# A change to a kernel

A Trainium2 kernel in Tile. Each change is traced through the code before it is run; then its result is given, and at the end why.

## The inputs

From the reference program:

~~~python
D_MODEL = 1024
BATCH = 1
SEQ = 512
DEPTH = 1
DEC_BATCH = 8
DEC_SEQ = 1
PAST_LEN = 4096
PAGE_SIZE = 128
GM_WIDTH = D_MODEL
GM_GROUPS = 4
GM_GROUP_DIM = GM_WIDTH // GM_GROUPS
GM_CHUNK = 128
RET_HEADS = 4
RET_DK = D_MODEL // RET_HEADS
RET_DV = 2 * RET_DK
RET_QK = RET_HEADS * RET_DK
RET_V = RET_HEADS * RET_DV
RET_CHUNK = 128
ROPE_BASE = 10000.0
D_FF = 4 * D_MODEL
EPS = 1e-6
IN_WIDTH = 2 * GM_WIDTH + 2 * RET_QK + 2 * RET_V + 2 * D_MODEL
SPLITS = [GM_WIDTH, 2 * GM_WIDTH, 2 * GM_WIDTH + RET_QK, 2 * GM_WIDTH + 2 * RET_QK,
          2 * GM_WIDTH + 2 * RET_QK + RET_V, 2 * GM_WIDTH + 2 * RET_QK + 2 * RET_V]
kernel_name = "hybrid_gmlp_retention_decoder_step"
_first_inputs = setup_inputs
_narrow_inputs = setup_inputs
~~~

The reference program's inputs, by name, type and shape:

~~~text
x_prompt: float32 [1, 512, 1024]
x_sample: float32 [8, 1, 1024]
state_ret: float32 [1, 8, 4, 256, 512]
norm_mix_g: float32 [1, 1024]
w_in: float32 [1, 1024, 10240]
b_gate: float32 [1, 2048]
gm_ln_g: float32 [1, 1024]
gm_ln_b: float32 [1, 1024]
gm_w_s: float32 [1, 4, 128, 128]
gm_b_s: float32 [1, 4, 128]
w_proj_gm: float32 [1, 1024, 1024]
w_proj_ret: float32 [1, 2048, 1024]
w_out: float32 [1, 1024, 1024]
norm_ffn_g: float32 [1, 1024]
w_up: float32 [1, 1024, 4096]
w_down: float32 [1, 4096, 1024]
norm_final_g: float32 [1024]
~~~

## The kernel

This version passes the check below. Parts that the changes do not touch are left out, as marked.

~~~python
from contextlib import ExitStack
import numpy as np
import concourse.bass as bass
import concourse.tile as tile
from concourse import mybir
from concourse._compat import with_exitstack
F32 = mybir.dt.float32
R = mybir.dt.float32r
AF = mybir.ActivationFunctionType
ALU = mybir.AluOpType
PSUM = bass.MemoryType.PSUM
DRAM = bass.MemoryType.DRAM
P = 128
DM = 1024
SEQ = 512
NS = 8
HC = 260
NH = 4
DK = 256
DV = 512
FF = 4096
EPS = 1e-6
PAST = 4096
N_WARM = 22
LA = 4
PRODS = ("1", "2", "4", "6", "5", "7", "3")
STEPS = ((4, 1, 1, 1), (2, 2, 2, 1), (2, 2, 3, 0))
PLAIN = (("a", 0, 0), ("b", 0, 128), ("c", 4, 0), ("d", 4, 128))
WHERE = {**{q: (k, c) for q, k, c in PLAIN}, "1": (0, 0), "2": (4, 0), "4": (4, 128), "7": ("s", 0), "5": ("s", 1), "6": ("s", 2), "3": ("s", 3)}
OPERAND = {"1": 0, "2": 2, "3": 3, "5": 4, "7": 5, "6": 6, "4": 7}
NC = 8
GAPS = ((7, 7, 1, 12, 9), (7, 4, 5, 3, 4), (7, 3, 3, 5, 11), (8, 5, 14, 4, 7))
U0, V0, Q0, K0, VR0, GR0, GA0, GB0 = 0, 1024, 2048, 3072, 4096, 6144, 8192, 9216
def f32(ap):
    return ap.bitcast(F32)
def ffn_order():
# ... lines 37 to 40 left out
    for c in range(1, NC):
        for i in range(2):
            b = 2 * c + i
            p, d = [("u", b, q) for q in PRODS], [("d", c - 1, 4 * i + n) for n in range(4)]
            for n, k in enumerate(STEPS[0 if b == 2 else 2 if b == 2 * NC - 1 else 1]):
                yield from p[:k]
                del p[:k]
# ... lines 48 to 50 left out
def ccols(c):
    return c // 2, (c % 2) * 128
@with_exitstack
def trunk_kernel(ctx: ExitStack, tc: tile.TileContext, t: dict, o: dict):
    nc = tc.nc
    V, S, PE, G = nc.vector, nc.scalar, nc.tensor, nc.gpsimd
    gam = [1.0 - 2.0 ** (-5.0 - h) for h in range(NH)]
    base = ctx.enter_context(tc.tile_pool(name="base", bufs=1))
    ps_mm = ctx.enter_context(tc.tile_pool(name="ps_mm", bufs=2, space=PSUM))
    psx = ExitStack()
    ps_s = psx.enter_context(tc.tile_pool(name="ps_s", bufs=1, space=PSUM))
    ps_x = psx.enter_context(tc.tile_pool(name="ps_x", bufs=2, space=PSUM))
    dram = ctx.enter_context(tc.tile_pool(name="dram", bufs=1, space=DRAM))
    h1_d = dram.tile([8, P, 2 * HC], F32, name="h1_d")
    gb_d = dram.tile([8, P, 2 * HC], F32, name="gb_d")
    row_d = [dram.tile([NS, 1024], F32, name=f"row_d{h}") for h in range(NH)]
    w_in = t["w_in"][0]
    tasks, done = [], set()
    def advance(T):
        try:
            w = next(T[0])
            T[1] = 1 if w is None else w
            return True
        except StopIteration:
            return False
    def spawn(g, now=True):
        T = [g, 1]
        if not now or advance(T):
            tasks.append(T)
    def micro():
        for T in list(tasks):
            if isinstance(T[1], int):
                T[1] -= 1
                if T[1] > 0:
                    continue
            elif not T[1]():
                continue
            if not advance(T):
                tasks.remove(T)
    def has(*keys):
        return lambda: all(k in done for k in keys)
    def until(*keys):
        n = 0
        while not has(*keys)():
            micro()
            n += 1
            assert n < 2000, [k for k in keys if k not in done]
    blocks, halves, sums_of = [], [], set()
    def add_block(src, uses):
        blocks.append(src)
        halves.extend((len(blocks) - 1, k0, c0, label) for label, k0, c0 in uses)
    def add_run(w, c, n, label, i0=0):
        for i in range(0, n, 2):
            add_block(w[:, c + 128 * i:c + 128 * (i + 2)],
                      [(f"{label}{i0 + i + j}", 4 * kh, 128 * j) for j in range(2) for kh in range(2)])
    def add_pb(h):
        for i in range(2):
            add_block(t["w_proj_ret"][0][DV * h:DV * (h + 1), 512 * i:512 * (i + 1)],
                      [(f"pb{h}_{4 * i + j}", 0, 128 * j) for j in range(4)])
    def build_stream():
# ... lines 111 to 113 left out
        for i in range(0, 8, 4):
            add_run(w_in, GA0 + 128 * i, 4, "ga", i)
            add_run(t["w_proj_gm"][0], 128 * i, 4, "pa", i)
        for h in range(NH):
            add_run(w_in, K0 + DK * h, 2, f"k{h}_")
            add_run(w_in, Q0 + DK * h, 2, f"q{h}_")
# ... lines 120 to 124 left out
        add_run(w_in, GB0, 8, "gb")
        add_pb(NH - 1)
        add_run(t["w_out"][0], 0, 8, "wo")
        where = {}
        for kind, b, q in ffn_order():
            if kind == "u":
# ... lines 131 to 135 left out
                halves.append((where[kind, b], *WHERE[q], f"up{b}_{q}"))
            else:
                if (kind, b, q // 4) not in where:
                    where[kind, b, q // 4] = len(blocks)
# ... lines 140 to 142 left out
    raw_t, wt, sum_t = {}, {}, {}
    reads = [len({"s1", "s2", "s3", "s4"}) if b in sums_of else 0 for b in range(len(blocks))]
    for b, k0, _, _ in halves:
        reads[b] += k0 != "s"
# ... lines 147 to 151 left out
    def load_to(n, need=0):
        while st["part"] < min(n, 4 * len(blocks)):
# ... lines 154 to 156 left out
            if part == 0:
# ... lines 158 to 160 left out
                raw_t[i] = base.tile([P, kt, src.shape[1]], F32, tag="raw", bufs=3, name="raw")
# ... lines 162 to 164 left out
    def sums(b):
# ... lines 166 to 168 left out
        raw = raw_t[b]
        q11, q12, q21, q22 = (raw[:, k:k + 4, c:c + 128] for c in (0, 128) for k in (0, 4))
        z = sum_t[b] = st["spool"].tile([P, 4, 4, 128], F32, tag="sums", name="sums")
# ... lines 172 to 177 left out
    def split(i):
# ... lines 179 to 183 left out
        pool, bufs = st["wpool"](i)
        wh = pool.tile([P, 4, 128], R, tag="wh", bufs=bufs, name="wh")
        wl = pool.tile([P, 4, 128], R, tag="wl", bufs=bufs, name="wl")
        if k0 == "s":
            yield has(("sum", b, c0))
            src = sum_t[b][:, c0]
        else:
            src = raw_t[b][:, k0:k0 + 4, c0:c0 + 128]
        S.activation(out=wh, in_=src, func=AF.Copy)
# ... lines 193 to 197 left out
    def split_to(n):
        while st["split"] <= min(n, len(halves) - 1):
            spawn(split(st["split"]))
            st["split"] += 1
    def take(label):
        i = st["use"]
        assert halves[i][3] == label, (halves[i], label)
        split_to(i + LA)
        b, j = halves[i][0], nth[i]
        load_to(4 * (b + 2) + (-(-4 * j // (count[b] - 1)) if j else 0))
        while i not in wt:
            micro()
        st["use"] += 1
        return wt.pop(i)
    def prod(ps, w2, j, k, x2, hhs, first, last):
        (wh, wl), (xh_, xl_) = w2, x2
        for q, (w, x) in enumerate(((wh, xh_), (wh, xl_), (wl, xh_))):
            for hh in hhs:
                PE.matmul(ps[:, hh, :HC], lhsT=w[:, j, :], rhs=x[:, k, hh, :],
                          start=(first and q == 0), stop=(last and q == 2))
    def half(ps, label, x2, k0, first, last, need=None):
        w2 = take(label)
        for j in range(4):
            micro()
            if need is not None:
                until((need, k0 + j))
            prod(ps, w2, j, k0 + j, x2, (0, 1), first and j == 0, last and j == 3)
    def mm_tile():
        return ps_mm.tile([P, 2, 512], F32, tag="mm", name="mm")
    def x_tile():
        return ps_x.tile([P, 4, 128], F32, tag="x", name="xps")
    def item(label, x2, need=None, ps=None):
        ps = mm_tile() if ps is None else ps
        half(ps, label, x2, 0, True, False, need)
        half(ps, label, x2, 4, False, True, need)
        return ps
    def tmp():
        return base.tile([P, 2, HC], F32, tag="tmp", bufs=4, name="tmp")
    def tmp4():
        r = base.tile([P, 2 * HC], F32, tag="m4", bufs=2, name="tmp4")
        return r[:, :512].rearrange("p (a b) -> p a b", a=4)
    def hilo(oh, ol, src):
        S.activation(out=oh, in_=src, func=AF.Copy)
        yield
        V.tensor_tensor(out=ol, in0=src, in1=f32(oh), op=ALU.subtract)
    def flat(z):
        return z.rearrange("p h c -> p (h c)")
    def hs8(z):
        return z.rearrange("p (h s) -> p h s", h=2)
    def halves_of(pt):
        return pt.rearrange("p (h a) b -> p h (a b)", h=2)
    gm = ExitStack()
    xp = ExitStack()
    xpool = xp.enter_context(tc.tile_pool(name="xpool", bufs=1, side="right"))
    gpool = gm.enter_context(tc.tile_pool(name="gpool", bufs=1))
    ident = base.tile([P, P], F32, name="ident")
    xT = gpool.tile([P, 8, 2, HC], F32, tag="gu", name="xT")
    vec = base.tile([P, 40], F32, name="vec")
    src0 = blocks[0].rearrange("(k p) c -> p k c", p=P)
    raw0 = raw_t[0] = base.tile([P, 8, 256], F32, tag="raw", bufs=3, name="raw")
    st["part"] = 4
    def x_in(a, b):
        nc.sync.dma_start(out=xT[:, a:b], in_=t["xT"][:, a:b])
    def w_in0(a, b):
        nc.sync.dma_start(out=raw0[:, a:b], in_=src0[:, a:b])
# ... lines 263 to 274 left out
    ones = base.tile([P, P], F32, name="ones")
    V.memset(ones, 1.0)
    warm = ones.bitcast(mybir.dt.bfloat16)
    neghalf = base.tile([P, 8], F32, name="neghalf")
    G.memset(neghalf, -0.5)
    S.activation(out=neghalf, in_=neghalf, func=AF.Copy)
    ps_w = ps_s.tile([P, 2, 512], F32, tag="st", name="ps_w")
    for i in range(N_WARM):
        PE.matmul(ps_w[:, i % 2, :256], lhsT=warm[:, :P], rhs=warm, start=True, stop=True)
    xh = xpool.tile([P, 8, 2, HC], R, name="xh")
    xl = xpool.tile([P, 8, 2, HC], R, name="xl")
    X = (xh, xl)
    fw = [(base.tile([P, 4, 128], R, tag="wh", bufs=LA + 1, name="wh"),
           base.tile([P, 4, 128], R, tag="wl", bufs=LA + 1, name="wl")) for _ in range(4)]
    st["split"] = st["use"] = 4
    reads[0] = 0
    def first_split(k0, n):
        for j in range(2):
            wh, wl = fw[2 * (k0 // 4) + j]
            ks = slice(k0 % 4, k0 % 4 + n)
            src = raw0[:, k0:k0 + n, 128 * j:128 * (j + 1)]
            S.activation(out=wh[:, ks], in_=src, func=AF.Copy)
            V.tensor_tensor(out=wl[:, ks], in0=src, in1=f32(wh[:, ks]), op=ALU.subtract)
    for k in range(8):
        if k in (2, 4):
            first_split(k, 4 if k == 4 else 2)
        S.activation(out=xh[:, k], in_=xT[:, k], func=AF.Copy, scale=g_mix[:, k:k + 1])
        V.scalar_tensor_tensor(out=xl[:, k], in0=xT[:, k], scalar=g_mix[:, k:k + 1], in1=f32(xh[:, k]),
# ... lines 303 to 305 left out
    cbig = base.tile([P, 544], F32, name="cbig")
    nc.scalar.dma_start(out=cbig, in_=t["c_tab"])
    mask = cbig[:, 0:512].rearrange("p (h i) -> p h i", h=NH)
    kd = cbig[:, 512:528].rearrange("p (h c) -> p h c", h=NH)
    og = cbig[:, 528:532]
    og2 = cbig[:, 532:536]
    sel = base.tile([P, 8], R, name="sel")
    cosr = xpool.tile([P, 2, HC], F32, name="cosr")
    sinr = xpool.tile([P, 2, HC], F32, name="sinr")
    nc.scalar.dma_start(out=cosr, in_=t["c_cos"])
    nc.scalar.dma_start(out=sinr, in_=t["c_sin"])
    def rsqrt_mean(dst, src, scale, n=P):
        V.tensor_scalar(out=dst, in0=src, scalar1=scale, scalar2=EPS, op0=ALU.mult, op1=ALU.add)
        G.tensor_tensor(out=dst, in0=dst, in1=neghalf[:n, :dst.shape[-1]], op=ALU.pow)
    def bcast_rows(rs, out, lag, banks):
        dg = base.tile([P, 2 * HC], F32, tag="m4", bufs=2, name="dg")
# ... lines 322 to 332 left out
    rb = base.tile([P, 2, HC], F32, tag="rb", name="rb")
    def x_banks():
        return [x_tile().rearrange("p a b -> p (a b)") for _ in range(2)]
    rst = base.tile([P, 5], F32, name="rst")
    def token_rsqrt(pool, sq, key, lag, banks):
        rs = rst
        sqs = pool.tile([P, 8], F32, name="sqs")
        V.memset(rs, 1.0)
# ... lines 341 to 354 left out
    def x_norm():
        sq = gpool.tile([P, 2, HC], F32, tag="sw", name="xsq")
        for k in range(8):
            z = sq if k == 0 else tmp()
            S.activation(out=z, in_=xT[:, k], func=AF.Square)
            if k:
# ... lines 361 to 366 left out
        S.activation(out=sel, in_=cbig[:, 536:544], func=AF.Copy)
        V.tensor_tensor(out=kd, in0=kd, in1=rst[:, 0:4].unsqueeze(1).to_broadcast([P, NH, 4]), op=ALU.mult)
    def scaled(ps):
        z = tmp()
        V.tensor_tensor(out=z, in0=ps[:, :, :HC], in1=rb, op=ALU.mult)
        return z
    smpv = gpool.tile([P, 8, 8], F32, name="smpv")
    lng = gpool.tile([P, DM], F32, name="lng")
    lnb = gpool.tile([P, DM], F32, name="lnb")
    bsb = gpool.tile([P, 4, 128], F32, name="bsb")
    w00 = gpool.tile([P, 4], F32, name="w00")
    ws2 = gpool.tile([P, 4, 2, 128], R, name="ws2")
    GM = {}
    def ws_prep():
# ... lines 381 to 386 left out
        wsn = flat(gpool.tile([P, 2, HC], F32, tag="sw", name="wsn"))[:, :512].rearrange("p (g i) -> p g i", g=4)
# ... lines 388 to 395 left out
    def v_task(m, ps):
        if m < 2:
            z = gpool.tile([P, 2, 2, HC], F32, tag="xg", bufs=2, name="vraw")[:, 0]
            S.copy(out=z, in_=ps[:, :, :HC])
        yield has("rb")
        if m == 0:
            GM["vtok"] = gpool.tile([P, 4, DM], F32, tag="vtok", name="vtok")
        if m < 2:
            V.tensor_tensor(out=z, in0=z, in1=rb, op=ALU.mult)
        else:
            z = scaled(ps)
        yield
        S.activation(out=z, in_=z, func=AF.Gelu_apprx_tanh)
        yield 3
        V.tensor_copy(out=hs8(smpv[:, m, :]), in_=z[:, :, 256:HC])
        pt = x_tile()
        for c in range(4):
            hh, off = ccols(c)
            PE.transpose(pt[:, c, :], z[:, hh, off:off + 128], ident)
        yield
        (S.copy if m % 2 else V.tensor_copy)(out=GM["vtok"][:, :, 128 * m:128 * (m + 1)], in_=pt)
        done.add(("v", m))
    spawn(x_norm(), now=False)
    ps0, ps1 = mm_tile(), mm_tile()
    for k in range(8):
        micro()
        for m, ps in ((0, ps0), (1, ps1)):
            prod(ps, fw[2 * (k // 4) + m], k % 4, k, X, (0, 1), k == 0, k == 7)
        if k == 3:
            split_to(4)
    spawn(v_task(0, ps0))
    spawn(v_task(1, ps1))
    spawn(ws_prep(), now=False)
    for m in range(2, 8):
        ps = item(f"v{m}", X, ps=ps_s.tile([P, 2, 512], F32, tag="st", name="ps_v2") if m == 2 else None)
        spawn(v_task(m, ps))
    vnh = gpool.tile([P, 4, DM], R, name="vnh")
    vnl = gpool.tile([P, 4, DM], R, name="vnl")
    gu = gpool.tile([P, 8, 2, HC], F32, tag="gu", name="gu")
    al = gpool.tile([P, 8, 2, HC], R, name="al")
    mixs = gpool.tile([P, 8, 8], F32, name="mixs")
    mv = gpool.tile([P, 5, 2], F32, name="mv")
    gvs = gpool.tile([NS, DM], F32, tag="vs", name="gvs")
    def ln(src, c, n):
        junk = gpool.tile([P, 2, 2, HC], F32, tag="xg", bufs=2, name="junkl").rearrange("p a h c -> p (a h c)")[:n, :DM]
        mu, rs = mv[:n, c, 0:1], mv[:n, c, 1:2]
        S.activation(out=junk, in_=src, func=AF.Copy, accum_out=mu)
        yield
        V.tensor_scalar(out=mu, in0=mu, scalar1=-1.0 / DM, scalar2=None, op0=ALU.mult)
        yield
        S.activation(out=junk, in_=src, func=AF.Square, bias=mu, accum_out=rs)
        V.scalar_tensor_tensor(out=src, in0=src, scalar=mu, in1=lng[:n], op0=ALU.add, op1=ALU.mult)
        yield 5
        rsqrt_mean(rs, rs, 1.0 / DM, n)
        yield 3
        V.scalar_tensor_tensor(out=src, in0=src, scalar=rs, in1=lnb[:n], op0=ALU.mult, op1=ALU.add)
        yield
        if c < 4:
            yield from hilo(vnh[:, c, :], vnl[:, c, :], src)
            done.add(("vn", c))
            return
        G.dma_start(out=o["gm_v"].rearrange("l s o d -> (l s o) d"), in_=src)
        yield 5
        pt = x_tile()
        pv = pt[:, 0, :64].rearrange("p (k s) -> p k s", k=8)
        for k in range(8):
            PE.transpose(pv[:, k, :], src[:, 128 * k:128 * (k + 1)], ident[:NS, :NS])
        yield 14
        for g in range(4):
            V.tensor_scalar(out=mixs[:, 2 * g:2 * g + 2, :], in0=pv[:, 2 * g:2 * g + 2, :],
                            scalar1=w00[:, g:g + 1], scalar2=bsb[:, g, 0:1], op0=ALU.mult, op1=ALU.add)
        done.add("mixs")
    def ln_all():
        yield has(*[("v", m) for m in range(8)])
        vtok = GM["vtok"]
        spawn(ln(vtok[:, 0, :], 0, P))
        yield
        for j in range(2):
            pt = x_tile()
            for k in range(4):
                PE.transpose(pt[:NS, k, :], smpv[:, 4 * j + k, :], ident)
            yield
            S.copy(out=gvs[:, 512 * j:512 * (j + 1)], in_=pt[:NS].rearrange("p a b -> p (a b)"))
        yield 5
        spawn(ln(vtok[:, 1, :], 1, P))
        yield 8
        spawn(ln(gvs, 4, NS))
        yield 12
        spawn(ln(vtok[:, 2, :], 2, P))
        yield 8
        spawn(ln(vtok[:, 3, :], 3, P))
    def gating_all():
        yield has("ws", "mixs", *[("vn", c) for c in range(4)])
        yield
        GM["ah"] = gpool.tile([P, 8, 2, HC], R, tag="vtok", name="ah")
        for ct in range(8):
            yield has(("u", ct))
            g = ct // 2
            m4 = tmp4()
            pw = ps_s.tile([P, 2, 512], F32, tag="st", name="ps_g") if ct % 2 else None
            for hh in range(2):
                pt = x_tile().rearrange("p (a l) b -> p a l b", a=2) if pw is None else \
                    pw[:, hh].rearrange("p (a l b) -> p a l b", a=2, l=2)
                for a in range(2):
                    c = 2 * hh + a
                    cs = slice(128 * ct, 128 * (ct + 1))
                    PE.matmul(pt[:, a], lhsT=vnh[:, c, cs], rhs=ws2[:, g], start=True, stop=False,
                              skip_group_check=True)
                    PE.matmul(pt[:, a, 0], lhsT=vnl[:, c, cs], rhs=ws2[:, g, 0], start=False, stop=True,
                              skip_group_check=True)
                yield 2
                if pw is None:
                    z = m4[:, 2 * hh:2 * hh + 2]
                    S.copy(out=z, in_=pt[:, :, 1])
                    V.tensor_tensor(out=z, in0=pt[:, :, 0], in1=z, op=ALU.add)
            if pw is not None:
                pv = pw.rearrange("p h (a l b) -> p (h a) l b", a=2, l=2)
                S.copy(out=m4, in_=pv[:, :, 1])
                V.tensor_tensor(out=m4, in0=pv[:, :, 0], in1=m4, op=ALU.add)
            spawn(gate_evac(ct, g, m4))
    def gate_evac(ct, g, m4):
        V.tensor_tensor(out=m4, in0=m4, in1=bsb[:, g, :].unsqueeze(1).to_broadcast([P, 4, 128]), op=ALU.add)
        a = gu[:, ct]
        V.tensor_tensor(out=a[:, :, 256:HC], in0=a[:, :, 256:HC], in1=hs8(mixs[:, ct, :]), op=ALU.mult)
        V.tensor_tensor(out=a[:, :, 0:256], in0=a[:, :, 0:256], in1=halves_of(m4), op=ALU.mult)
        yield 8
        yield from hilo(GM["ah"][:, ct], al[:, ct], a)
        done.add(("a", ct))
    def u_task(m, ps):
        z = scaled(ps)
        yield 4
        S.activation(out=gu[:, m], in_=z, func=AF.Gelu_apprx_tanh)
        done.add(("u", m))
    spawn(ln_all(), now=False)
    spawn(gating_all(), now=False)
    for m in range(8):
        spawn(u_task(m, item(f"u{m}", X)))
    def ga_task(m, ps):
        if m % 2 == 0:
            GM["gaz"] = gpool.tile([P, 2, 2, HC], F32, tag="xg", bufs=2, name="gaz")
        z = GM["gaz"][:, m % 2]
        V.tensor_tensor(out=z, in0=ps[:, :, :HC], in1=rb, op=ALU.mult)
        GM["ga", m] = z
        yield 8
        S.activation(out=z, in_=z, func=AF.Sigmoid, bias=b_gate[:, m:m + 1])
        done.add(("ga", m))
    def pa_task(m, ps):
        z = GM["ga", m]
        yield has(("ga", m))
        V.tensor_tensor(out=z, in0=z, in1=ps[:, :, :HC], op=ALU.mult)
        G.dma_start(out=h1_d[m], in_=flat(z))
    for m in range(0, 8, 4):
        for j in range(4):
            spawn(ga_task(m + j, item(f"ga{m + j}", X)))
        if m == 0:
            until(("a", 0))
        for j in range(4):
            spawn(pa_task(m + j, item(f"pa{m + j}", (GM["ah"], al), "a")))
    while len(tasks):
        micro()
    gm.close()
    late = ctx.enter_context(tc.tile_pool(name="late", bufs=1))
    acc = late.tile([P, 8, 2, HC], F32, tag="acc", name="pbacc")
    hs = ExitStack()
    hp = hs.enter_context(tc.tile_pool(name="hp", bufs=1))
    state = t["state_ret"][0]
    rT = {}
    def rot():
        return hp.tile([P, 2, HC], F32, tag="rot", bufs=4, name="rot")
    def pb_items(h):
        until(("rs", h), *[("r", h, e) for e in range(4)])
        for m in range(8):
            ps = mm_tile()
            half(ps, f"pb{h}_{m}", rT[h], 0, True, True)
            yield m, ps
        done.add(("pb", h))
    class Head:
        pass
    def rope_first(ps):
        a, b = rot(), rot()
        V.tensor_tensor(out=a, in0=ps[:, :, :HC], in1=cosr, op=ALU.mult)
        V.tensor_tensor(out=b, in0=ps[:, :, :HC], in1=sinr, op=ALU.mult)
        return a, b
    def rope_second(ps, a, b):
        c, d = rot(), rot()
        V.tensor_tensor(out=c, in0=ps[:, :, :HC], in1=sinr, op=ALU.mult)
        V.tensor_tensor(out=d, in0=ps[:, :, :HC], in1=cosr, op=ALU.mult)
        V.tensor_tensor(out=a, in0=a, in1=c, op=ALU.subtract)
        V.tensor_tensor(out=b, in0=b, in1=d, op=ALU.add)
    def make_head(h):
        H = Head()
        g = gam[h]
        H.smp = hp.tile([P, 8, 8], F32, tag="smp", bufs=2, name="smp")
        H.ot = {}
        H.sp = {}
        def samp_cols(j, z):
            V.tensor_copy(out=hs8(H.smp[:, j, :]), in_=z[:, :, 256:HC])
        def k_task(ps, a, b):
            rope_second(ps, a, b)
            yield has(("step", h - 1, 3)) if h else 1
            H.kh = hp.tile([P, 2, 2, HC], R, tag="vkh", name="kh")
            H.kl = hp.tile([P, 2, 2, HC], R, tag="vkl", name="kl")
            H.kth = hp.tile([P, 4, DK], R, tag="kth", name="kth")
            H.ktl = hp.tile([P, 4, DK], R, tag="ktl", name="ktl")
            for d, z in enumerate((a, b)):
                yield from hilo(H.kh[:, d], H.kl[:, d], z)
                samp_cols(2 + d, z)
            done.add(("k", h))
            yield 6
            for d, z in enumerate((a, b)):
                pt = x_tile()
                for c in range(4):
                    hh, off = ccols(c)
                    PE.transpose(pt[:, c, :], z[:, hh, off:off + 128], ident)
                yield 2
                m4 = tmp4()
                V.tensor_tensor(out=m4, in0=pt, in1=kd[:, h, :].unsqueeze(2).to_broadcast([P, 4, 128]), op=ALU.mult)
                yield 6
                ks = slice(128 * d, 128 * (d + 1))
                yield from hilo(H.kth[:, :, ks], H.ktl[:, :, ks], m4)
            done.add(("kt", h))
        def q_task(ps, a, b):
            rope_second(ps, a, b)
            yield
            H.q = hp.tile([P, 2, 4, 2, 128], R, tag="q", name="q")
            for d, z in enumerate((a, b)):
                qv = H.q[:, d].rearrange("p (h a) l b -> p h a l b", h=2)
                yield from hilo(qv[:, :, :, 0, :], qv[:, :, :, 1, :],
                                z[:, :, 0:256].rearrange("p h (a b) -> p h a b", a=2))
                samp_cols(d, z)
            yield has(("k", h))
            yield 8
            m4 = tmp4()
            for hh in range(2):
                pt = x_tile().rearrange("p (a l) b -> p a l b", a=2)
                for a in range(2):
                    kc = slice(128 * a, 128 * (a + 1))
                    for d in range(2):
                        PE.matmul(pt[:, a], lhsT=H.kh[:, d, hh, kc], rhs=H.q[:, d, 2 * hh + a],
                                  start=(d == 0), stop=False, skip_group_check=True)
                    for d in range(2):
                        PE.matmul(pt[:, a, 0], lhsT=H.kl[:, d, hh, kc], rhs=H.q[:, d, 2 * hh + a, 0],
                                  start=False, stop=(d == 1), skip_group_check=True)
                    yield 2
                z = m4[:, 2 * hh:2 * hh + 2]
                for a in range(2):
                    sc = rst[:, 2 * hh + a:2 * hh + a + 1]
                    S.activation(out=z[:, a], in_=pt[:, a, 1], func=AF.Copy, scale=sc)
                    V.scalar_tensor_tensor(out=z[:, a], in0=pt[:, a, 0], scalar=sc, in1=z[:, a],
                                           op0=ALU.mult, op1=ALU.add)
                V.tensor_tensor(out=z, in0=z, in1=mask[:, h, :].unsqueeze(1).to_broadcast([P, 2, 128]), op=ALU.mult)
            yield
            H.sh = hp.tile([P, 4, 128], R, tag="sh", name="sh")
            H.sl = hp.tile([P, 4, 128], R, tag="sl", name="sl")
            yield from hilo(H.sh, H.sl, m4)
            done.add(("s", h))
        def v_task(e, ps):
            z = tmp()
            S.copy(out=z, in_=ps[:, :, :HC])
            V.tensor_tensor(out=hs8(H.smp[:, 4 + e, :]), in0=z[:, :, 256:HC], in1=rb[:, :, 256:HC], op=ALU.mult)
            done.add(("vs", h, e))
            yield 2
            yield has(("s", h))
            if e == 0:
                H.vh = hp.tile([P, 4, DV], R, tag="vkh", name="vh")
                H.vl = hp.tile([P, 4, DV], R, tag="vkl", name="vl")
            pt = x_tile()
            for c in range(4):
                hh, off = ccols(c)
                PE.transpose(pt[:, c, :], z[:, hh, off:off + 128], ident)
            yield
            es = slice(128 * e, 128 * (e + 1))
            yield from hilo(H.vh[:, :, es], H.vl[:, :, es], pt)
            done.add(("vt", h, e))
        def o_norm(c, po):
            ss = hp.tile([P, 1], F32, tag="ss", bufs=2, name="ss")
            ob = hp.tile([P, DV], F32, tag="ob", bufs=4, name="ob")
            S.activation(out=ob, in_=po, func=AF.Square, accum_out=ss)
            S.activation(out=ob, in_=po, func=AF.Copy)
            yield
            V.tensor_scalar(out=ss, in0=ss, scalar1=og2[:, h:h + 1], scalar2=EPS, op0=ALU.mult, op1=ALU.add)
            G.tensor_tensor(out=ss, in0=ss, in1=neghalf[:, 0:1], op=ALU.pow)
            yield
            V.tensor_scalar(out=ss, in0=ss, scalar1=og[:, h:h + 1], scalar2=None, op0=ALU.mult)
            yield
            S.activation(out=ob, in_=ob, func=AF.Copy, scale=ss)
            H.ot[c] = ob
            done.add(("o", h, c))
        def steps():
            yield has(("kt", h), ("s", h), *[("vt", h, e) for e in range(4)])
            yield 2
            st_ps = ps_s.tile([P, 2, DV], F32, tag="st", name="st_ps")
            Sh = Sl = None
            for c in range(4):
                hh, off = ccols(c)
                po = x_tile().rearrange("p a b -> p (a b)")
                mms = [(H.sh[:, c, :], H.vh[:, c, :]), (H.sh[:, c, :], H.vl[:, c, :]), (H.sl[:, c, :], H.vh[:, c, :])]
                if c:
                    for d in range(2):
                        qh, ql = H.q[:, d, c, 0], H.q[:, d, c, 1]
                        mms += [(qh, Sh[:, d, :]), (ql, Sh[:, d, :]), (qh, Sl[:, d, :])]
                for n, (a, b) in enumerate(mms):
                    PE.matmul(po, lhsT=a, rhs=b, start=(n == 0), stop=(n == len(mms) - 1))
                spawn(o_norm(c, po))
                yield
                for d in range(2):
                    ks = slice(128 * d, 128 * (d + 1))
                    for n, (a, b) in enumerate(((H.kth, H.vh), (H.kth, H.vl), (H.ktl, H.vh))):
                        PE.matmul(st_ps[:, d, :], lhsT=a[:, c, ks], rhs=b[:, c, :],
                                  start=(c == 0 and n == 0), stop=(c == 3 and n == 2), skip_group_check=True)
                done.add(("step", h, c))
                yield
                if c < 3:
                    Sh = hp.tile([P, 2, DV], R, tag="Sh", name="Sh")
                    Sl = hp.tile([P, 2, DV], R, tag="Sl", name="Sl")
                    dec = float(g ** (128 * (c + 1)))
                    for d in range(2):
                        S.activation(out=Sh[:, d], in_=st_ps[:, d], func=AF.Copy, scale=dec)
                        yield
                        V.scalar_tensor_tensor(out=Sl[:, d], in0=st_ps[:, d], scalar=dec, in1=f32(Sh[:, d]),
                                               op0=ALU.mult, op1=ALU.subtract)
                    yield 3
                else:
                    dec = float(g ** 511)
                    for d in range(2):
                        fin = base.tile([P, 2 * HC], F32, tag="m4", bufs=2, name="fin")
                        S.activation(out=fin[:, :DV], in_=st_ps[:, d, :], func=AF.Copy, scale=dec)
                        G.dma_start(out=o["new_p"][0, 0, h, 128 * d:128 * (d + 1), :], in_=fin[:, :DV])
                        yield 14
        def gr_task(e, ps):
            z = scaled(ps)
            yield
            sg = rot()
            S.activation(out=sg, in_=z, func=AF.Silu)
            yield
            if e == 0:
                H.sgs = hp.tile([P, 4, 2, 4], F32, tag="sgs", bufs=2, name="sgs")
            V.tensor_copy(out=H.sgs[:, e], in_=sg[:, :, 256:HC])
            done.add(("sgs", h, e))
            yield has(*([("pb", h - 1)] if h else []), *[("o", h, c) for c in range(4)])
            yield 3
            if h not in rT:
                rT[h] = (hp.tile([P, 4, 2, HC], R, tag="rh", name="rh"),
                         hp.tile([P, 4, 2, HC], R, tag="rl", name="rl"))
            rh, rl = rT[h]
            pt = x_tile()
            for c in range(4):
                PE.transpose(pt[:, c, :], H.ot[c][:, 128 * e:128 * (e + 1)], ident)
            yield
            z = sg[:, :, 0:256]
            V.tensor_tensor(out=z, in0=halves_of(pt), in1=z, op=ALU.mult)
            yield
            yield from hilo(rh[:, e, :, 0:256], rl[:, e, :, 0:256], z)
            done.add(("r", h, e))
        sview = state[:, h].rearrange("s (b i) e -> s b i e", i=16)
        oview = o["new_s"][0][:, h].rearrange("s (b i) e -> s b i e", i=16)
        def sp_load(i):
            if i < 16:
                H.sp[i] = hp.tile([P, DV], F32, tag="sp", bufs=4, name="sp")
                nc.sync.dma_start(out=H.sp[i], in_=sview[:, :, i, :])
        def samples():
            yield has(*([("rs", h - 1)] if h else []), *[("vs", h, e) for e in range(4)])
            yield 3
            for j in range(2):
                pt = x_tile()
                for k in range(4):
                    PE.transpose(pt[:NS, k, :], H.smp[:, 4 * j + k, :], ident)
                pf = pt[:NS].rearrange("p a b -> p (a b)")
                yield
                srow = hp.tile([NS, 512], F32, tag="os", bufs=2, name="srow")
                if j == 0:
                    S.copy(out=srow[:, 0:256], in_=pf[:, 0:256])
                    S.mul(out=srow[:, 256:512], in_=pf[:, 256:512], mul=DK ** -0.5)
                else:
                    S.copy(out=srow, in_=pf)
                G.dma_start(out=row_d[h][:, 512 * j:512 * (j + 1)], in_=srow)
            qp = hp.tile([P, 16], F32, tag="qp", bufs=2, name="qp")
            kp = hp.tile([P, 16], F32, tag="kp", bufs=2, name="kp")
            vp = hp.tile([P, DV], F32, tag="vp", name="vp")
            so = hp.tile([P, DV], F32, tag="so", name="so")
            G.dma_start(out=qp, in_=row_d[h][:, 0:256].rearrange("s (b i) -> s b i", i=16))
            G.dma_start(out=kp, in_=row_d[h][:, 256:512].rearrange("s (b i) -> s b i", i=16))
            G.dma_start(out=vp, in_=row_d[h][:, 512:1024].unsqueeze(1).to_broadcast([NS, 16, DV]))
            for i in range(3):
                sp_load(i)
            yield 12
            for i in range(16):
                sp = H.sp.pop(i)
                S.mul(out=sp, in_=sp, mul=float(g))
                yield
                V.scalar_tensor_tensor(out=sp, in0=vp, scalar=kp[:, i:i + 1], in1=sp, op0=ALU.mult, op1=ALU.add)
                G.dma_start(out=oview[:, :, i, :], in_=sp)
                yield
                if i == 0:
                    V.tensor_scalar(out=so, in0=sp, scalar1=qp[:, 0:1], scalar2=None, op0=ALU.mult)
                else:
                    V.scalar_tensor_tensor(out=so, in0=sp, scalar=qp[:, i:i + 1], in1=so, op0=ALU.mult, op1=ALU.add)
                yield st["gap"] - 2
                sp_load(i + 3)
            soh, sol = (hp.tile([P, DV], R, tag=tag, bufs=n, name="so2") for tag, n in (("vp", 1), ("sp", 4)))
            yield from hilo(soh, sol, so)
            yield 11
            po = x_tile().rearrange("p a b -> p (a b)")
            PE.matmul(po[:NS, :], lhsT=sel, rhs=soh, start=True, stop=False)
            PE.matmul(po[:NS, :], lhsT=sel, rhs=sol, start=False, stop=True)
            yield
            ss = hp.tile([P, 1], F32, tag="ss", bufs=2, name="ss_s")
            os_ = hp.tile([NS, DV], F32, tag="os", bufs=2, name="os_")
            S.activation(out=os_, in_=po[:NS], func=AF.Square, accum_out=ss[:NS])
            S.copy(out=os_, in_=po[:NS])
            yield 3
            rsqrt_mean(ss[:NS], ss[:NS], 1.0 / DV, NS)
            yield 2
            S.activation(out=os_, in_=os_, func=AF.Copy, scale=ss[:NS])
            yield has(*[("r", h, e) for e in range(4)])
            yield
            rh, rl = rT[h]
            pt = x_tile()
            pv = pt[:, 0, :32].rearrange("p (e s) -> p e s", e=4)
            for e in range(4):
                PE.transpose(pv[:, e, :], os_[:, 128 * e:128 * (e + 1)], ident[:NS, :NS])
            yield
            rs = tmp4()[:, 0, :32].rearrange("p (e s) -> p e s", e=4)
            for hh in range(2):
                z = rs[:, :, 4 * hh:4 * hh + 4]
                V.tensor_tensor(out=z, in0=pv[:, :, 4 * hh:4 * hh + 4], in1=H.sgs[:, :, hh], op=ALU.mult)
            yield
            for hh in range(2):
                yield from hilo(rh[:, :, hh, 256:HC], rl[:, :, hh, 256:HC], rs[:, :, 4 * hh:4 * hh + 4])
            done.add(("rs", h))
        H.k_task, H.q_task, H.v_task, H.gr_task = k_task, q_task, v_task, gr_task
        H.steps, H.samples = steps, samples
        return H
    def acc_task(h, m, ps):
        if h == 1:
            S.copy(out=acc[:, m], in_=ps[:, :, :HC])
        else:
            V.tensor_tensor(out=acc[:, m], in0=acc[:, m], in1=ps[:, :, :HC], op=ALU.add)
    for h in range(NH):
        H = make_head(h)
        st["gap"] = GAPS[h][0]
        a, b = rope_first(item(f"k{h}_0", X))
        spawn(H.k_task(item(f"k{h}_1", X), a, b))
        spawn(H.samples(), now=False)
        spawn(H.steps(), now=False)
        a, b = rope_first(item(f"q{h}_0", X))
        spawn(H.q_task(item(f"q{h}_1", X), a, b))
        st["gap"] = GAPS[h][1]
        for e in range(4):
            spawn(H.v_task(e, item(f"vr{h}_{e}", X)))
        st["gap"] = GAPS[h][2]
        for e in range(4):
            if h and e == 2:
                st["gap"] = GAPS[h][3]
                for m, ps in pb_items(h - 1):
                    acc_task(h, m, ps)
                st["gap"] = GAPS[h][4]
            spawn(H.gr_task(e, item(f"gr{h}_{e}", X)))
    st["gap"] = 4
    def gb_task(m, ps):
        z = scaled(ps)
        b = rot()
        nc.sync.dma_start(out=flat(b), in_=h1_d[m])
        yield 6
        S.activation(out=z, in_=z, func=AF.Sigmoid, bias=b_gate[:, 8 + m:9 + m])
        yield 7
        G.dma_start(out=gb_d[m], in_=flat(z))
        V.tensor_tensor(out=acc[:, m], in0=acc[:, m], in1=z, op=ALU.mult)
        yield 8
        V.tensor_tensor(out=acc[:, m], in0=acc[:, m], in1=b, op=ALU.add)
        done.add(("gb", m))
    for m in range(8):
        spawn(gb_task(m, item(f"gb{m}", X)))
    until(*[("gb", m) for m in range(8)])
    xp.close()
    f0s = ExitStack()
    f0 = f0s.enter_context(tc.tile_pool(name="f0", bufs=1, side="right"))
    h2 = (f0.tile([P, 8, 2, HC], R, name="hh_t"), f0.tile([P, 8, 2, HC], R, name="hl_t"))
    lds = {}
    def ld(pool, tag, i):
        a = pool.tile([P, 2, HC], F32, tag=tag, bufs=4, name="ld")
        if i < 8:
            nc.sync.dma_start(out=flat(a), in_=gb_d[i])
        else:
            nc.sync.dma_start(out=a, in_=t["xT"][:, i - 8])
        lds[i] = a
    def h_task(m, ps):
        z = lds.pop(m)
        V.tensor_tensor(out=z, in0=z, in1=ps[:, :, :HC], op=ALU.mult)
        V.tensor_tensor(out=z, in0=z, in1=acc[:, m], op=ALU.add)
        yield 9
        yield from hilo(h2[0][:, m], h2[1][:, m], z)
        done.add(("h", m))
    for i in range(3):
        ld(hp, "rot", i)
    for m, ps in pb_items(NH - 1):
        spawn(h_task(m, ps))
        if m < 5:
# ... lines 894 to 896 left out
    fsm = ctx.enter_context(tc.tile_pool(name="fsm", bufs=1))
    st["spool"] = fsm
    gps = ExitStack()
    gp = gps.enter_context(tc.tile_pool(name="gp", bufs=1))
    f0b = f0s.enter_context(tc.tile_pool(name="f0b", bufs=1, side="right"))
    XS = (gp.tile([P, 4, 8, HC], R, name="xsh"), gp.tile([P, 4, 8, HC], R, name="xsl"))
    x1 = late.tile([P, 8, 2, HC], F32, tag="acc", name="x1")
    sq = fsm.tile([P, 2, HC], F32, name="sq")
    def wo_task(m, ps):
# ... lines 906 to 908 left out
        S.activation(out=xh_, in_=x1[:, m], func=AF.Copy, scale=g_ffn[:, m:m + 1])
        z = sq if m == 0 else tmp()
        S.activation(out=z, in_=x1[:, m], func=AF.Square)
        yield
# ... lines 913 to 919 left out
    def xs_sums():
        for k in range(4):
            yield has(("sq", k + 4))
            yield 2
            q = fsm.tile([P, 4, HC], F32, tag="xq", name="xq")
            r = fsm.tile([P, 4, HC], F32, tag="xr", name="xr")
# ... lines 926 to 946 left out
    ps_u = ctx.enter_context(tc.tile_pool(name="ps_u", bufs=1, space=PSUM))
    def bank(tag):
        return ps_u.tile([P, 512], F32, tag=tag, name=f"b{tag}")
    def norm_banks():
        return bank("C"), bank("D")
    def ffn_norm():
        yield has(*[("sq", m) for m in range(8)])
        yield
        yield from token_rsqrt(fsm, sq, "rb2", (4, 3, 4), norm_banks)
        f0s.close()
        F["pool"] = ctx.enter_context(tc.tile_pool(name="f1", bufs=1, side="right"))
        fin_setup(F["pool"])
        done.add("f1")
    F, U = {}, {}
    def snap(b, key, src):
        yield
        z = U[b, key] = fsm.tile([P, HC], F32, tag="snap", bufs=4, name="snap")
        S.copy(out=z, in_=src)
        done.add(("snap", b, key))
    def up_task(b):
# ... lines 967 to 973 left out
        if b % 2 == 0:
            yield has("f1")
            F["a", b // 2] = [F["pool"].tile([P, 4, 2, HC], R, tag=n, bufs=2, name=n) for n in ("ah2", "al2")]
# ... lines 977 to 980 left out
    def act_task(b, i, x, y):
        yield has("rb2")
        V.scalar_tensor_tensor(out=y, in0=x, scalar=0.0, in1=rb, op0=ALU.max, op1=ALU.mult)
        yield 2
        S.activation(out=y, in_=y, func=AF.Square)
        yield 2
        f = 2 * (b % 2) + i
        ah, al = F["a", b // 2]
        yield from hilo(ah[:, f], al[:, f], y)
        done.add(("a2", b // 2, f))
    def up_plain(q):
# ... lines 992 to 995 left out
        for j in range(4):
            micro()
            until(("g", 4 * kh + j))
            for n, (w, x) in enumerate(((w2[0], XS[0]), (w2[0], XS[1]), (w2[1], XS[0]))):
                for hh in range(2):
                    PE.matmul(ps[:, hh, :HC], lhsT=w[:, j, :], rhs=x[:, j, 2 * kh + hh], start=(kh + j + n == 0),
# ... lines 1002 to 1004 left out
    def plain_task(i, ps):
        yield has("f1")
        if i == 0:
            F["a", 0] = [F["pool"].tile([P, 4, 2, HC], R, tag=n, bufs=2, name=n) for n in ("ah2", "al2")]
        yield from act_task(0, i, ps[:, :, :HC], tmp())
    def up_product(b, q):
# ... lines 1011 to 1020 left out
        for k in range(4):
# ... lines 1022 to 1025 left out
            xh_, xl_ = XS[0][:, k, op], XS[1][:, k, op]
            for n, (w, x) in enumerate(((wh, xh_), (wh, xl_), (wl, xh_))):
                PE.matmul(ps, lhsT=w[:, k, :], rhs=x, start=(first and k + n == 0), stop=(k == 3 and n == 2),
                          skip_group_check=True)
# ... lines 1030 to 1032 left out
    def down_task(m, ps):
        yield
        V.tensor_tensor(out=x1[:, m], in0=x1[:, m], in1=ps[:, :, :HC], op=ALU.add)
    def fin_setup(pool):
        F["sq"] = pool.tile([P, 2, HC], F32, name="fin_sq")
        F["z"] = pool.tile([P, 2, HC], F32, name="fin_z")
        F["rs"] = pool.tile([P, 2, 3], F32, name="rs3")
    def fin_task(m, ps, hh):
        x = x1[:, m, hh]
        V.tensor_tensor(out=x, in0=x, in1=ps, op=ALU.add)
        yield
        z = F["sq"][:, hh] if m == 0 else F["z"][:, hh] if m == 7 else tmp()[:, 0]
        S.activation(out=z, in_=x, func=AF.Square)
        if 0 < m < 7:
            yield
            V.tensor_tensor(out=F["sq"][:, hh], in0=F["sq"][:, hh], in1=z, op=ALU.add)
        done.add(("fin", m, hh))
    cols = (slice(0, 128), slice(128, 256), slice(HC - 128, HC))
    def fin_norm(hh):
# ... lines 1052 to 1054 left out
        za = mm_tile()
        zb, pb = (bank(z) for z in "AB") if hh else (lambda z: (z[:, 0], z[:, 1]))(mm_tile())
        pts = (za[:, 0, 0:1], za[:, 1, 0:1], zb[:, 0:1])
        for pt, c in zip(pts, cols):
            PE.matmul(pt, lhsT=F["sq"][:, hh, c], rhs=ones[:, 0:1], start=True, stop=False)
        yield has(("fin", 7, hh))
        if hh:
            fin_pair(*rest.pop(0))
        else:
            yield 2
        for pt, c in zip(pts, cols):
# ... lines 1066 to 1073 left out
        if hh:
            while rest:
                fin_pair(*rest.pop(0))
        else:
            yield 2
        dg = base.tile([P, 2 * HC], F32, tag="m4", bufs=2, name="dg2")[:, :HC]
        for q, n in enumerate((128, 128, 4)):
            V.tensor_scalar(out=dg[:, 128 * q:128 * q + n], in0=ident[:, 128 - n:], scalar1=rs[:, q:q + 1],
                            scalar2=None, op0=ALU.mult)
# ... lines 1083 to 1094 left out
    def fin_pair(hh, m, pb):
        for i in (m, m + 1):
            y = x1[:, i, hh]
            V.scalar_tensor_tensor(out=y, in0=y, scalar=g_fin[:, i:i + 1], in1=pb, op0=ALU.mult, op1=ALU.mult)
        q = nc.scalar if m % 4 else nc.sync
        q.dma_start(out=o["yT"][:, m:m + 2, hh], in_=x1[:, m:m + 2, hh])
    spawn(ffn_norm(), now=False)
    n_last = len(halves) - 8
    for kind, c, q in ffn_order():
        if kind == "u":
            up_product(c, q) if c else up_plain(q)
        elif c < NC - 1:
            until(*[("a2", c, k) for k in range(4)])
# ... lines 1108 to 1111 left out
    wp = ctx.enter_context(tc.tile_pool(name="wp", bufs=1))
    st["wpool"] = lambda i: (base, LA + 1) if i < n_last + 4 else (wp, 4)
    spawn(fin_norm(0), now=False)
    spawn(fin_norm(1), now=False)
    ww = {}
    for hh in range(2):
        for m in range(8):
# ... lines 1119 to 1122 left out
            ah, al = F["a", NC - 1]
            for i, k in enumerate((0, 1, 3, 2)):
                if k % 2 == 0:
                    micro()
                until(("a2", NC - 1, k))
                for n, (w, x) in enumerate(((wh, ah), (wh, al), (wl, ah))):
                    PE.matmul(ps, lhsT=w[:, k, :], rhs=x[:, k, hh, :], start=(i + n == 0), stop=(i == 3 and n == 2))
            spawn(fin_task(m, ps, hh))
    while tasks:
        micro()
def constants():
# ... lines 1134 to 1141 left out
    tab = np.zeros((P, 544), np.float64)
    for h in range(NH):
        g = 1.0 - 2.0 ** (-5.0 - h)
        tab[:, 128 * h:128 * (h + 1)] = np.where(j[None, :] >= j[:, None], g ** -j[:, None], 0.0) / 16.0
# ... lines 1146 to 1153 left out
_INS = ["x_prompt", "x_sample", "state_ret", "norm_mix_g", "w_in", "b_gate", "gm_ln_g", "gm_ln_b", "gm_w_s", "gm_b_s",
        "w_proj_gm", "w_proj_ret", "w_out", "norm_ffn_g", "w_up", "w_down", "norm_final_g"]
_OUTS = [("yT", (P, 8, 2, HC)), ("new_p", (1, 1, NH, DK, DV)), ("new_s", (1, NS, NH, DK, DV)),
         ("gm_v", (1, NS, 1, DM))]
def layout(inputs):
    a = {n: np.ascontiguousarray(inputs[n]) for n in _INS}
    x, xs = a["x_prompt"][0], a["x_sample"][:, 0]
    cols = np.concatenate([x[:256], xs[:4], x[256:], xs[4:]], axis=0)
    a["xT"] = np.ascontiguousarray(cols.reshape(2, HC, 8, P).transpose(3, 2, 0, 1))
    vecs = np.concatenate([a["norm_mix_g"][0], a["norm_ffn_g"][0], a["b_gate"][0], a["norm_final_g"]]).reshape(40, P)
    a["vecs"] = np.ascontiguousarray(vecs.T)
    a["wsT"] = np.ascontiguousarray(a["gm_w_s"][0].transpose(2, 0, 1))
    a.update(constants())
    return a
def _build(arrays):
    import concourse.bacc as bacc
    nc = bacc.Bacc("TRN2", target_bir_lowering=False, num_devices=1)
    t = {}
    for name, a in arrays.items():
        t[name] = nc.dram_tensor(f"in_{name}", a.shape, mybir.dt.from_np(a.dtype), kind="ExternalInput").ap()
    o = {name: nc.dram_tensor(f"out_{name}", shape, F32, kind="ExternalOutput").ap() for name, shape in _OUTS}
    with tile.TileContext(nc) as tc:
        with tc.manual_schedule():
            trunk_kernel(tc, t, o)
    return nc
def kernel(**inputs):
    from concourse.bass_utils import run_bass_kernel_spmd
    arrays = layout(inputs)
    nc = _build(arrays)
    r = run_bass_kernel_spmd(nc, [{f"in_{n}": a for n, a in arrays.items()}], core_ids=[0])
    out = {n: r.results[0][f"out_{n}"] for n, _ in _OUTS}
    rows = np.ascontiguousarray(out["yT"].transpose(2, 3, 1, 0)).reshape(2, HC, DM)
    y_p, y_s = (np.ascontiguousarray(z) for z in (rows[:, :256], rows[:, 256:]))
    return (y_p.reshape(1, SEQ, DM), y_s.reshape(NS, 1, DM), out["new_p"], out["new_s"], out["gm_v"])
~~~

## The check

Each version is built for the chip and then run in the instruction-level simulator with its race detector on. The run must end, and the outputs must be finite and agree with the reference within bounds. A version can fail by a data race, a semaphore race, a deadlock, NaN or inf, wrong values, a read of memory that it has not written, or a refusal by the build. The simulator fills memory that was never written with NaN and refuses most reads of bytes that still belong to an earlier tile. Tile gives a tile its slot at its first write; tiles of one tag take their slots in the order in which the code first writes them, while other ready work may be reordered; a deadlock over slots is found when the kernel is built. The race detector takes semaphore waits and drains, with what follows from them, as order. Queue order serves between TensorE's matmuls and transposes, except in the row-tile case below; on another engine it does not order a compute instruction's write after an earlier compute instruction's read, whatever the distance. It also counts as data races, when nothing orders them, two engines on one PSUM bank and 32-partition quadrant, reads included; two matmuls from different row tiles of one tiling mode into one bank and quadrant; and two Pool instructions in which different Q7 cores both read or both write the same 16 partitions, the cores being counted from each operand's start partition. A wait on an engine's compute instruction covers its earlier compute instructions. Most reads of SBUF or PSUM bytes last written under another tensor's name are refused, padding included.

## Change 1, to the kernel above

~~~diff
--- before.py
+++ after.py
@@ -507,10 +507,12 @@
                 if pw is None:
                     z = m4[:, 2 * hh:2 * hh + 2]
                     S.copy(out=z, in_=pt[:, :, 1])
+                    yield
                     V.tensor_tensor(out=z, in0=pt[:, :, 0], in1=z, op=ALU.add)
             if pw is not None:
                 pv = pw.rearrange("p h (a l b) -> p (h a) l b", a=2, l=2)
                 S.copy(out=m4, in_=pv[:, :, 1])
+                yield
                 V.tensor_tensor(out=m4, in0=pv[:, :, 0], in1=m4, op=ALU.add)
             spawn(gate_evac(ct, g, m4))
     def gate_evac(ct, g, m4):
@@ -638,9 +640,11 @@
                                   start=False, stop=(d == 1), skip_group_check=True)
                     yield 2
                 z = m4[:, 2 * hh:2 * hh + 2]
-                for a in range(2):
-                    sc = rst[:, 2 * hh + a:2 * hh + a + 1]
+                scs = [rst[:, 2 * hh + a:2 * hh + a + 1] for a in range(2)]
+                for a, sc in enumerate(scs):
                     S.activation(out=z[:, a], in_=pt[:, a, 1], func=AF.Copy, scale=sc)
+                yield
+                for a, sc in enumerate(scs):
                     V.scalar_tensor_tensor(out=z[:, a], in0=pt[:, a, 0], scalar=sc, in1=z[:, a],
                                            op0=ALU.mult, op1=ALU.add)
                 V.tensor_tensor(out=z, in0=z, in1=mask[:, h, :].unsqueeze(1).to_broadcast([P, 2, 128]), op=ALU.mult)
@@ -652,9 +656,10 @@
         def v_task(e, ps):
             z = tmp()
             S.copy(out=z, in_=ps[:, :, :HC])
+            yield
             V.tensor_tensor(out=hs8(H.smp[:, 4 + e, :]), in0=z[:, :, 256:HC], in1=rb[:, :, 256:HC], op=ALU.mult)
             done.add(("vs", h, e))
-            yield 2
+            yield
             yield has(("s", h))
             if e == 0:
                 H.vh = hp.tile([P, 4, DV], R, tag="vkh", name="vh")
@@ -794,7 +799,7 @@
                 sp_load(i + 3)
             soh, sol = (hp.tile([P, DV], R, tag=tag, bufs=n, name="so2") for tag, n in (("vp", 1), ("sp", 4)))
             yield from hilo(soh, sol, so)
-            yield 11
+            yield 11 if h == NH - 1 else 7
             po = x_tile().rearrange("p a b -> p (a b)")
             PE.matmul(po[:NS, :], lhsT=sel, rhs=soh, start=True, stop=False)
             PE.matmul(po[:NS, :], lhsT=sel, rhs=sol, start=False, stop=True)
~~~

### Trace

1. The hunks, in order.
 - `gating_all`, `pw is None` branch: a `yield` between `S.copy` (PSUM tag `x`, 2 slots, to `m4`) and the Vector add.
 - `gating_all`, `pw` branch: the same with tag `st` (1 slot, 2 banks).
 - `q_task`: both Scalar evacuations of `pt` are grouped, then a `yield`, then both `V.scalar_tensor_tensor`. It touches `x`, `m4` (2 slots) and `rst`.
 - Head `v_task`: a `yield` between `S.copy` and the `H.smp` write. `yield 2` becomes `yield`.
 - `samples`: `yield 11` becomes 7 for heads 0 to 2.

2. Data order. In every moved pair the Vector add reads `z`, which Scalar wrote, so read-after-write on `z` puts it behind the copy. Both engines read one PSUM bank (`x_tile` is 4*128*4 = 2048 bytes). In `q_task` the order is now S0, S1, V0, V1 on that bank. The Trainium skill's PSUM page counts two engines on one bank and quadrant as a collision, reads included. V0 needs S0 through `z[:, 0]`, but does anything hold it behind S1? Tile serializes any same-bank pair of two engines within one tensor, and `pt` is one tensor. That closes it. Operands and shapes are as before, and `scs` holds the same [P,1] slices of `rst`.

3. Slots in `gating_all`. Could another task take `x`, `m4` or `st` during the new pause? The generator begins after `has("ws", "mixs", ...("vn", c))`, so `v_task` and `ln` have made their transposes. `u_task`, `ga_task` and `pa_task` take no `x`, `m4` or `st`. `gate_evac` makes its three `m4`/`gu` operations before `yield 8`, so `m4` is spent before the next `tmp4()`. Each `pt` is read out before the next is opened. The loop gains 12 ticks, one per even-`ct` half and one per odd `ct`. `until(("a", 0))` and `need` absorb them, and `while len(tasks)` empties the list before `gm.close()`.

4. Head `v_task`. `("vs", h, e)` is now set one tick after the spawn, with the `smp` write emitted just before it. `samples` waits on all four. The check of `has(("s", h))` still falls on spawn+3 (before: 2+1; now: 1+1+1). The second half of `z` comes from `S.copy`, so nothing reads `ps` late.

5. Ticks of `q_task`, with T the spawn tick (one tick per `micro`, 8 per item). T+4: `yield 8`. T+12 and T+14: matmuls, since `yield 2` is inside `for a`. T+16: Scalar. T+17: Vector, then the second `pt`. T+21: Scalar. T+22: Vector. T+23: `H.sh`. T+24: `("s", h)` set, against T+22 before. `v_task` e0, e1, e2 and e3 spawn at T+8, T+16, T+24 and T+32.

6. `x` slots after `s`. At T+24 e0 and e1 both transpose: two tiles open. Scalar reads at T+25, Vector at T+26. e2 can transpose at T+27 only. So two, unless `samples` of the previous head opens a third. That would matter: at T+24 the e2 spawn emits `S.copy(out=z, in_=ps...)`, which needs matmuls later on TensorE. A `po` opened at T+24 and freed by Scalar at T+25 would make a cycle.

7. Does `samples` reach there? Let head 0 start at tick 0. Samples 0: `vs` at 65, transposes at 69 and 70, i=0 at 83. The period is 3 while the gap is 1, then 7, then 4, so the loop ends at 158. `po` is at 159+7 = 166, `pv` at 174, `rs` at 178. Head 1 has T = 128, window 152 to 154: clear. `pb_items(0)` at 176 waits two ticks in `until`, which only calls `micro`.

8. Samples 1: transposes at 182 and 183, i=0 at 196, loop end near 268, `po` at 276, `pv` at 284. Head 2 starts at 226, T = 258. `po` falls within q's second `pt` (275 to 280): two open. The e0/e1 window is 282 to 284, and `pv` at 284 precedes their Vector reads in the list: a third open tile. Is that a cycle? TensorE then waits for e0's Vector subtract, emitted in the same `micro` pass. No instruction between them needs a later matmul, so Vector frees the slot. One tick earlier gives the same: nothing spawns between T+24 and T+32. Two ticks earlier the tile freed is `pv`, which Vector reads, and Vector does not wait behind e2's Scalar copy. It closes, though with a narrow margin.

9. Samples 2: i=0 at 309, gaps 5, 11, 8, 5, loop end near 410, `po` at 418, `pv` at 426, `rs` near 430. Head 3 starts at 354, T = 386, window 410 to 412: clear. e3 transposes at 421 and is freed at 423. `steps` opens a `po` at 426 but `o_norm` reads it at once. Samples 3 keeps 11. Its tail lies near 530 to 542, in the `gb` items, with no q or v task alive.

10. `m4` slots. The k tiles close at T+11 (start+43). q's is open from T+16 to T+24. `rs` opens at 175 (head 1: T+47), 285 (T+27) and 427 (T+41). `fin` has its write and DMA emitted together. At most two are open at once.

11. `tmp` (4 slots): e0 and e1 hold `z` until T+24, e2 opens after that, so at most three. Tags `vkh`/`vkl`: `H.vh` is first written at T+25, after the last matmul reading `kh`. `sel`, `soh` and `sol` are written before `po` at the shorter pause too, held by data dependence and not by the tick count.

12. Limits: `split`, `load_to` and `sums` are partly left out, so extra ticks in `take` are not counted. They move all tasks together, but a wait can shift the spawn grid against `samples`.

13. Weighing. No new memory access is unordered, and nothing is read before it is written. The riskiest place is slot order of `x` in head 2, where the `pv` transposes meet e0 and e1. The line that closes it is `yield from hilo(H.vh[:, :, es], H.vl[:, :, es], pt)`, whose Vector read needs no later matmul. The forecast is a pass, with a small remaining chance of a slot deadlock if the real ticks differ.

Verdict before the run: it passes the check (chance of passing: 83 in 100).

### Result

The version deadlocked.

~~~text
DeadlockException: Deadlock detected!
Tile raw_5964 (needed by I-5965, InstDMACopy from kernel.py::163) is waiting for a slot of tag 'raw' (without tag= or offset=, a tile's tag is its name) of pool 'base' (bufs=3); all of that tag's slots are held by raw_5398, raw_5565, raw_5743.
Tile xps_5624 (needed by I-5625, InstMatmult from kernel.py::821) is waiting for a slot of tag 'x' of pool 'ps_x' (bufs=2); all of that tag's slots are held by xps_5601, xps_5606.
If the tiles on a line above must be live at the same time, raise bufs= for their tag or give some of them another tag.
  line 1187, in kernel: nc = _build(arrays)
  line 1180, in _build: with tile.TileContext(nc) as tc:
~~~

## Trying a fix

Line 821 is `PE.transpose(pv[:, e, :], ...)` in `samples`; xps_5624 is `pv`. Holders xps_5601 and xps_5606 are five numbers apart, one tile and four transposes: e0 and e1 of head 2, which both wake on `("s", h)` at T+24. The 13 numbers before 5624 hold about one tick, so `pv` likely opens at T+25, which step 8 called harmless. `samples` precedes the v tasks in `tasks`: at T+26 it emits `in0=pv[...]` on Vector before both `hilo` subtracts. Vector waits for `pv`, `pv` for a slot, the slot for a subtract behind it. The pause of 7 brought `pv` there. raw_5964 (line 163) likely follows from the jam. A repair can keep `pv` out of that interval; waiting at `pv` itself holds for every head and keeps the pause.

~~~diff
--- before.py
+++ after.py
@@ -814,5 +814,5 @@
             S.activation(out=os_, in_=os_, func=AF.Copy, scale=ss[:NS])
             yield has(*[("r", h, e) for e in range(4)])
-            yield
+            yield lambda: ("s", h + 1) not in done or ("vt", h + 1, 1) in done
             rh, rl = rT[h]
             pt = x_tile()
~~~

In the tail of head 1 `pv` now waits from T+25 to T+27, after both subtracts are emitted at T+26. It then shares `x` with e2 only: two tiles, and its own Vector read at T+28 precedes e2's at T+29. `("rs", 1)` still comes before the last `("vs", 2, e)`, so later samples should keep their ticks. Elsewhere the condition should hold at once, and head 3 has no successor. A different real tick, or a fault hidden in later heads, remains possible. Chance of passing: 86 in 100.

The patched version passed the check.

The run confirms that keeping `pv` out of the interval removes the deadlock and that no second fault lay behind it; it was not run on a chip. The tick T+25 is counted, not printed by the run, and the link from `raw` to the jam stays a guess at left-out lines. The patch cures the fault and keeps every hunk, the 7 included. It gives up two ticks of overlap in the tail of head 1. No other printed place needs the wait.

## Why change 1 failed

The rule is that under `tc.manual_schedule()`, which makes each engine issue in the order written, an engine with a strict FIFO, which the Trainium skill's PSUM page states for VectorE, must not be given a reader of a waiting tile ahead of the operation that frees that tile's slot. Here emission order is the order of `for T in list(tasks)`, so the earlier `samples` goes before the later v tasks in each tick.

Before change 1 no such order arose. `("s", h)` came two ticks sooner, while `yield 11` put the `samples` tail four ticks later, so `pv` opened after the subtracts of e0 and e1 had been emitted. The tick counts alone protected these lines.

On a chip. The build stops while the instructions are being ordered, so no program exists and nothing reaches a chip.

The trace in hindsight. Step 8 reached the right place and closed it wrongly. It put `pv` at 284 with e0 and e1 at 282, then said: "One tick earlier gives the same: nothing spawns between T+24 and T+32." One tick earlier is T+25, the failing case. The step looked for spawned work and did not place the `pv` multiply, one `yield` after the transposes, against e0's subtract. So "No instruction between them needs a later matmul" is false at T+25.

Step 13 then named `yield from hilo(H.vh[:, :, es], H.vl[:, :, es], pt)` as the closing line, though its subtract is what gets stuck.

Step 8 also miscounted: "transposes at 182 and 183, i=0 at 196" is a tick late. `("rs", 0)` is set at 178 by the `samples` of head 0, which stands earlier in the task list, so the `samples` of head 1 passes its `has` in that same pass, and its `yield 3` ends at 181. Its loop then ends at 267, `po` opens at 275 and `pv` at 283, which is T+25 of head 2. The `rs` of step 10 for that head is a tick late in the same way: it opens at 284, T+26, not at 285. The failing case thus follows from the printed yields without the uncounted ticks of step 12. The message does not name the head.

To carry over. When a change shifts yields among tasks that share the slots of a tag, list for each tick offset the operations of each engine with an in-order queue, in task-list order. Check that on none of them a reader of the waiting tile is queued ahead of the operation that frees its slot.
